# A change to a kernel

A Trainium2 kernel in Tile for eight cores. Each change is traced through the code before it is run; then its result is given, and at the end why.

## The inputs

From the reference program:

~~~python
D_MODEL = 2048
BATCH = 1
SEQ = 1024
DEPTH = 1
D_MIX = D_MODEL
POOL_WIDTH = D_MIX // 2
N_POOL_GROUPS = 4
POOL_GROUP_WIDTH = POOL_WIDTH // N_POOL_GROUPS
POOL_WINDOWS = (2, 4, 8, 16)
ATTN_WIDTH = D_MIX - POOL_WIDTH
HEAD_DIM = 128
N_HEADS = ATTN_WIDTH // HEAD_DIM
N_KV_HEADS = 2
HEAD_GROUP = N_HEADS // N_KV_HEADS
IDX_HEADS = 16
IDX_DIM = 64
TOPK_MAX = 256
ATTN_BLOCK = 128
N_BUCKETS = 32
MAX_DISTANCE = 128
N_GROUPS = 4
EXPERTS_PER_GROUP = 8
N_EXPERTS = N_GROUPS * EXPERTS_PER_GROUP
TOPK_EXPERTS = 2
D_EXPERT = D_MODEL // 4
MOE_BLOCK = 128
EPS = 1e-6
NEG_INF = -1e30
P_IN = (POOL_WIDTH + N_HEADS * HEAD_DIM + 2 * N_KV_HEADS * HEAD_DIM
        + IDX_HEADS * IDX_DIM + IDX_DIM + IDX_HEADS)
kernel_name = "hybrid_pool_dsa_hmoe_block"
_drawn_inputs = setup_float32
def setup_float32(seed: int = 0) -> dict:
    key = jax.random.key(0)
    ks = jax.random.split(key, 20)
    f32 = jnp.float32
    nrm = lambda k, shape, sc: jax.random.normal(k, shape, f32) * sc
    return {
        "x": nrm(ks[0], (BATCH, SEQ, D_MODEL), 1.0),
        "c": nrm(ks[1], (BATCH, D_MODEL), 1.0),
        "w_ada": nrm(ks[2], (DEPTH, D_MODEL, 6 * D_MODEL), 0.5 * D_MODEL ** -0.5),
        "b_ada": nrm(ks[3], (DEPTH, 6 * D_MODEL), 0.02),
        "g_mix": 1.0 + nrm(ks[4], (DEPTH, D_MODEL), 0.05),
        "w_in": nrm(ks[5], (DEPTH, D_MODEL, P_IN), D_MODEL ** -0.5),
        "w_pool": nrm(ks[6], (DEPTH, N_POOL_GROUPS, POOL_GROUP_WIDTH, POOL_GROUP_WIDTH), POOL_GROUP_WIDTH ** -0.5),
        "pool_scale": 1.0 + nrm(ks[7], (DEPTH, POOL_WIDTH), 0.1),
        "rel_bias": nrm(ks[8], (N_BUCKETS, N_HEADS), 0.5),
        "w_out": nrm(ks[9], (DEPTH, D_MIX, D_MODEL), D_MIX ** -0.5),
        "g_ffn": 1.0 + nrm(ks[10], (DEPTH, D_MODEL), 0.05),
        "w_group": nrm(ks[11], (DEPTH, D_MODEL, N_GROUPS), D_MODEL ** -0.5),
        "b_group": nrm(ks[12], (DEPTH, N_GROUPS), 0.01),
        "w_router": nrm(ks[13], (DEPTH, D_MODEL, N_EXPERTS), D_MODEL ** -0.5),
        "b_router": nrm(ks[14], (DEPTH, N_EXPERTS), 0.01),
        "w_gate": nrm(ks[15], (DEPTH, N_EXPERTS, D_MODEL, D_EXPERT), D_MODEL ** -0.5),
        "w_up": nrm(ks[16], (DEPTH, N_EXPERTS, D_MODEL, D_EXPERT), D_MODEL ** -0.5),
        "w_down": nrm(ks[17], (DEPTH, N_EXPERTS, D_EXPERT, D_MODEL), D_EXPERT ** -0.5),
        "g_final": 1.0 + nrm(ks[18], (D_MODEL,), 0.05),
    }
def setup_float32(seed=0):
    import zlib
    import numpy as np
    out = dict(_drawn_inputs(seed))
    spreads = {}
    factors = {'g_mix': 3.957, 'rel_bias': 4.409, 'g_ffn': 3.101, 'b_group': 8.0, 'b_router': 8.0}
    for name, (base, spread) in spreads.items():
        noise = np.random.default_rng([zlib.crc32(name.encode()), seed]).standard_normal(out[name].shape)
        drawn = base * np.exp(spread * noise) if base else spread * noise
        out[name] = __import__('jax').numpy.asarray(drawn.astype(out[name].dtype))
    for name, factor in factors.items():
        out[name] = (out[name] * factor).astype(out[name].dtype)
    return out
def setup_inputs():
    return {k: jnp.asarray(v).astype(jnp.bfloat16) for k, v in setup_float32(0).items()}
~~~

## The kernel

This version passes the check below. Parts that the changes do not touch are left out, as marked.

~~~python
import math
from contextlib import ExitStack
import numpy as np
import ml_dtypes
import concourse.bass as bass
from concourse import mybir
from concourse.libnrt import (
    PhysicalAddress,
    get_dma_mask_from_physical,
    logical_to_physical_core_id,
)
from concourse.kernels.custom_comms.mesh import (
# ... lines 13 to 15 left out
BF = mybir.dt.bfloat16
# ... lines 17 to 27 left out
NEG = -1e30
TOPK = 256
N_BISECT = 14
MP = [(0, 256), (256, 512), (768, 512), (1280, 512), (1792, 256)]
# ... lines 32 to 34 left out
def input_shard_spec():
    return {
        "x": (None, CORES, None),
        "c": (None, CORES),
        "w_ada": (None, CORES, None),
        "w_gate": (None, CORES, None, None),
        "w_up": (None, CORES, None, None),
# ... lines 42 to 48 stand in the diff
    b = np.where(d < 16, d, large)
    return (np.arange(32)[:, None] == b[None, :]).astype(bf16)
def _pool_tables():
    tab = np.zeros((8, 128, 4, 2, 128), np.float32)
    t = np.arange(128)
    for pid in range(8):
        for g, w in enumerate((2, 4, 8, 16)):
            cnt = np.minimum(128 * pid + t + 1, w).astype(np.float32)
            inv = (np.float32(1) / cnt).astype(np.float32)
            win = (t[:, None] <= t[None, :]) & (t[:, None] > t[None, :] - w)
            W = (win * inv[None, :] - np.eye(128, dtype=np.float32))[::-1]
            tab[pid, :, g, 0] = W
            if pid > 0:
                rel = -1 - np.arange(16)
                P = (rel[:, None] > t[None, :] - w) * inv[None, :]
                tab[pid, 16 * (pid - 1):16 * pid, g, 1] = P
    return tab.reshape(8, 128, 4 * 2 * 128).astype(np.float16)
def kernel(tc, ins, outs):
    with tc.manual_schedule(engines={mybir.EngineType.PE, mybir.EngineType.SP}):
        emit(tc, ins, outs)
def emit(tc, ins, outs):
    nc = tc.nc
    V, S, PE, G, SP = nc.vector, nc.scalar, nc.tensor, nc.gpsimd, nc.sync
# ... lines 72 to 76 left out
    d_oh = nc.inline_tensor(_bucket_onehot(), name="k_oh")
# ... lines 78 to 85 left out
    pid = nc.partition_id()
    def dbg(name, ap):
        if DBG is None:
            return
        t = nc.dram_tensor("dbg_" + name, list(ap.shape), ap.dtype)
        G.dma_start(out=t[:], in_=ap)
    def after(inst, *deps):
        for d in deps:
            tc.add_manual_dep(inst.ins, d.ins.name, mybir.DependencyInfo(
                mybir.DependencyClass.Sync, mybir.DependencyReason.DATA), reason="issue order")
        return inst
    with tc.sbuf_pool(name="w", bufs=5) as wp, tc.sbuf_pool(name="p", bufs=1) as pool, ExitStack() as late, \
            tc.psum_pool(name="ps", bufs=2) as psb, tc.psum_pool(name="ps2", bufs=4) as pss, \
            tc.tile_pool(name="dr", bufs=1, space=bass.MemoryType.DRAM) as dr:
        def T(shape, dt, name, bufs=1, tag=None):
            return pool.tile(shape, dt, name=name, tag=tag or name, bufs=bufs)
# ... lines 102 to 105 left out
        def A1(shape, dt, name, bufs=1, tag=None):
            return pool1.tile(shape, dt, name=name, tag=tag or name, bufs=bufs)
        def A(shape, dt, name, bufs=1, tag=None):
            return cur[0].tile(shape, dt, name=name, tag=tag or name, bufs=bufs)
        def f4k(shape, dt, name):
            return A1(shape, dt, name, bufs=4, tag="f4k")
        def W(name, second=False):
            return wpools[1 if second else 0].tile([128, 8192], BF, name=name, tag="w")
        def PB(name, shape=(128, 1024), dt=F32):
            return psb.tile(list(shape), dt, name=name, tag="big")
        def PS(name, shape=(128, 512), dt=F32):
            return pss.tile(list(shape), dt, name=name, tag="sm")
# ... lines 118 to 136 left out
        S.dma_start(out=cT[:], in_=ins["c"][0].rearrange("(k p) -> p k", p=128), allow_slow_non_contiguous=True)
# ... lines 138 to 140 left out
        S.dma_start(out=pidc[:], in_=d_pid[bass.ds(pid, 1)].rearrange("o p f -> (o p) f"))
        identf, antif = pidc[:, 32:160], pidc[:, 160:288]
        bias_rows = T([128, 128], BF, "bias_rows")
        G.dma_start(out=bias_rows[0:96, :], in_=ins["b_ada"][0].rearrange("(r f) -> r f", f=128))
        G.dma_start(out=bias_rows[96:112, :], in_=ins["g_mix"][0].rearrange("(r f) -> r f", f=128))
        G.dma_start(out=bias_rows[112:128, :], in_=ins["g_ffn"][0].rearrange("(r f) -> r f", f=128))
        cb = T([128, 512], BF, "cb")
        S.dma_start(out=cb[:], in_=d_cbf[:])
        ident, J, triu_t, ones_t = (cb[:, i * 128:(i + 1) * 128] for i in range(4))
        wa = {}
        def load_ada(s, *deps):
# ... lines 152 to 154 left out
            for h in range(4):
                c0 = s * 4096 + h * 1024
# ... lines 157 to 165 left out
        V.tensor_copy(out=cf[:], in_=cT[:])
        ce = T([128, 2], F32, "ce")
        V.tensor_scalar(out=ce[:], in0=cf[:], scalar1=-1.0, scalar2=80.0, op0=ALU.mult, op1=ALU.min)
        S.activation(out=ce[:], in_=ce[:], func=ACT.Exp)
        V.tensor_scalar(out=ce[:], in0=ce[:], scalar1=1.0, scalar2=None, op0=ALU.add)
        V.reciprocal(out=ce[:], in_=ce[:])
        sil = T([128, 2], F32, "sil")
        V.tensor_tensor(out=sil[:], in0=cf[:], in1=ce[:], op=ALU.mult)
        silb = T([128, 2, 2], BF, "silb")
        V.tensor_copy(out=silb[:, :, 0], in_=sil[:])
        V.tensor_tensor(out=silb[:, :, 1], in0=sil[:], in1=silb[:, :, 0], op=ALU.subtract)
        modT = T([128, 96], F32, "modT")
        def mod_section(slot0, nslots, mid=None):
# ... lines 179 to 191 left out
            c0 = slot0 * 32
# ... lines 193 to 221 left out
        S.activation(out=xn, in_=xb[:], func=ACT.Square, accum_out=ss1[:])
# ... lines 223 to 238 left out
        V.scalar_tensor_tensor(out=a1[:], in0=modT[:, 16:32], scalar=1.0, in1=bT[:, 96:112], op0=ALU.add, op1=ALU.mult)
# ... lines 240 to 254 left out
        def proj_steps(ps, wv, n, act_t, cut=16, cs=slice(None)):
# ... lines 256 to 295 left out
        for _ in range(16):
            next(c0_steps)
        psB = proj(wB_t[:], 80, "psB")
        kif = A1([128, 144], F32, "kif")
        kif_i = S.copy(out=kif[:, 0:64], in_=psB[:, 0:64])
        S.copy(out=kif[:, 64:144], in_=psB[:, 0:80])
        wi = kif[:, 128:144]
        for _ in range(8):
            next(c0_steps)
        psKi = PS("psKi", (128, 128))
        PE.transpose(psKi[:], kif[:, 0:128], antif)
        payi = A1([128, 256], BF, "payi")
        S.copy(out=payi[:, 0:128], in_=psKi[:])
        V.tensor_tensor(out=payi[:, 128:256], in0=psKi[:], in1=payi[:, 0:128], op=ALU.subtract)
        kvi = A1([128, 8, 256], BF, "kvi", tag="kvi")
# ... lines 311 to 318 stand in the diff
        after(G.dma_start(out=poolw[:].rearrange("p a b c -> p (a b c)"),
                          in_=d_pool[bass.ds(pid, 1)].rearrange("o p f -> (o p) f")), kif_i)
        wpool = A1([128, 4, 2, 256], BF, "wpool")
        after(G.dma_start(out=wpool[:], in_=ins["w_pool"][0].rearrange("g (k p) d -> p g k d", p=128)), kif_i)
        psc_r = T([8, 128], BF, "psc_r")
        after(G.dma_start(out=psc_r[:], in_=ins["pool_scale"][0].rearrange("(r f) -> r f", f=128)), kif_i)
        wr = T([128, 16, 36], BF, "wr")
        after(G.dma_start(out=wr[:, :, 0:4], in_=ins["w_group"][0].rearrange("(k p) n -> p k n", p=128),
                          allow_slow_non_contiguous=True), kif_i)
        after(G.dma_start(out=wr[:, :, 4:36], in_=ins["w_router"][0].rearrange("(k p) n -> p k n", p=128),
                          allow_slow_non_contiguous=True), kif_i)
        rbb = T([128, 36], BF, "rbb")
        after(G.dma_start(out=rbb[:, 0:4], in_=ins["b_group"][0:1, :].to_broadcast([128, 4])), kif_i)
        after(G.dma_start(out=rbb[:, 4:36], in_=ins["b_router"][0:1, :].to_broadcast([128, 32])), kif_i)
        qin = f4k([128, 16, 2, 64], BF, "qin")
        qiT = A1([128, 16, 128], BF, "qiT")
        def qi_evac(ps, half):
# ... lines 336 to 348 left out
        S.activation(out=awi[:], in_=wi, func=ACT.Abs)
        S.activation(out=swi[:], in_=wi, func=ACT.Sign)
# ... lines 351 to 354 left out
        G.tensor_tensor(out=h16[:], in0=hhi[:], in1=hlo[:], op=ALU.add)
# ... lines 356 to 362 left out
        def kv_exchange(pay, vhl, kf):
            psV = PS("psV")
            PE.matmul(psV[:], lhsT=J, rhs=vhl[:], start=True, stop=True)
            S.copy(out=pay[:, 512:1024], in_=psV[:])
# ... lines 367 to 369 left out
            kT = f4k([128, 256], F32, "kT")
            payv = pay[:, 0:512].rearrange("p (a two b) -> p a two b", a=2, two=2)
            S.copy(out=payv[:, :, 0, :], in_=psK[:].rearrange("p (a b) -> p a b", a=2))
            S.copy(out=kT[:], in_=psK[:])
            G.tensor_tensor(out=payv[:, :, 1, :], in0=kT[:].rearrange("p (a b) -> p a b", a=2), in1=payv[:, :, 0, :],
                            op=ALU.subtract)
            tile_mesh_allgather_device(tc, kvt[:], pay[:], "R p f -> S p R f", replica_groups=RG, stream="kvt")
        def work():
            psA = PS("psA")
            yield from proj_steps(psA, wA, 512, (hhi, hlo))
            pay = A1([128, 1024], BF, "pay")
            kf = f4k([128, 512], F32, "kf")
            S.copy(out=kf[:], in_=psA[:])
# ... lines 383 to 394 stand in the diff
                for m, _ in enumerate(proj_steps(ps, wG[half], 512, (h16,))):
                    if half == 0 and m == 12:
                        kv_exchange(pay, vhl, kf)
                    yield
                S.copy(out=u16[:, half * 512:(half + 1) * 512], in_=ps[:])
            tile_mesh_allgather_device(tc, halo[:], u16[0:16], "R p f -> S (R p) f", replica_groups=RG, stream="halo")
            qf = f4k([128, 1024], F32, "qf")
            for half in range(2):
# ... lines 403 to 411 stand in the diff
                    PE.transpose(ps[:, j * 128:(j + 1) * 128], qf[:, (q + j) * 128:(q + j + 1) * 128], identf)
                hv = qhi[:, q:q + 4, :].rearrange("p a b -> p (a b)")
# ... lines 414 to 433 stand in the diff
            V.tensor_tensor(out=wrs[:, 1], in0=wrf[:], in1=wrs[:, 0], op=ALU.subtract)
            V.tensor_copy(out=g2b[:, 0], in_=modT[:, 80:96])
            V.tensor_tensor(out=g2b[:, 1], in0=modT[:, 80:96], in1=g2b[:, 0], op=ALU.subtract)
            shb = T([128, 2, 16], BF, "shb")
            V.tensor_copy(out=shb[:, 0], in_=sh2)
            V.tensor_tensor(out=shb[:, 1], in0=sh2, in1=shb[:, 0], op=ALU.subtract)
            psc_l = PS("ps_lgc", (128, 36))
            for i in range(2):
                for k in range(16):
# ... lines 443 to 453 stand in the diff
            for _ in range(n):
                if next(filler, 0) == 0:
                    return False
            return True
        psC1 = PS("psC1")
        c1_steps = proj_steps(psC1, wC[1], 512, (hhi, hlo))
        for n, _ in enumerate(c1_steps):
# ... lines 461 to 463 left out
        score = A1([128, 1024], F32, "score")
        keyf = f4k([128, 1024], F32, "keyf")
        G.iota(keyf[:], pattern=[[1, 1024]], base=0, channel_multiplier=0, allow_small_or_imprecise_dtypes=True)
        for h in range(16):
            if h == 3:
                qi_transposes(1)
            ps = PB(f"ps_sc{h}")
# ... lines 471 to 475 left out
            rl = f4k([128, 1024], F32, f"rl{h}")
            S.activation(out=rl[:], in_=ps[:], func=ACT.Relu, scale=awi[:, h:h + 1])
            if h == 0:
                V.tensor_scalar(out=score[:], in0=rl[:], scalar1=swi[:, 0:1], scalar2=None, op0=ALU.mult)
            else:
                V.scalar_tensor_tensor(out=score[:], in0=rl[:], scalar=swi[:, h:h + 1], in1=score[:],
# ... lines 482 to 488 stand in the diff
            V.tensor_reduce(out=lo_t[:], in_=score[:], axis=X, op=ALU.min)
            V.tensor_scalar(out=keyf[:], in0=keyf[:], scalar1=pidc[:, 0:1], scalar2=NEG, op0=ALU.is_gt, op1=ALU.mult)
            V.tensor_tensor(out=score[:], in0=score[:], in1=keyf[:], op=ALU.add)
            V.tensor_reduce(out=hi_t[:], in_=score[:], axis=X, op=ALU.max)
            cntj = f4k([128, 1024], F32, "cntj")
# ... lines 494 to 497 left out
            V.tensor_tensor(out=hi_t[:], in0=hi_t[:], in1=lo_t[:], op=ALU.subtract)
            V.tensor_scalar(out=wid[:], in0=pidc[:, 2:3 + N_BISECT], scalar1=hi_t[:], scalar2=None, op0=ALU.mult)
            V.tensor_tensor(out=mid[:], in0=lo_t[:], in1=wid[:, 0:1], op=ALU.add)
            yield
            for it in range(N_BISECT):
                w1 = wid[:, it + 1:it + 2]
                V.tensor_scalar(out=cntj[:], in0=score[:], scalar1=mid[:], scalar2=0.0, op0=ALU.is_ge, op1=ALU.add,
# ... lines 505 to 510 left out
            V.tensor_scalar(out=cntj[:], in0=score[:], scalar1=mid[:], scalar2=0.0, op0=ALU.is_ge, op1=ALU.add,
                            accum_out=cnt[:])
            low = f4k([128, 1024], F32, "low")
            V.scalar_tensor_tensor(out=low[:], in0=cntj[:], scalar=2 * NEG, in1=score[:], op0=ALU.mult, op1=ALU.add)
# ... lines 515 to 517 left out
            for j in range(8):
                V.memset(idx8[:, j:j + 1], float(TOPK - 1 - j))
            e8 = T([128, 8], F32, "e8")
            thr = T([128, 1], F32, "thr")
            last_cnt = V.tensor_scalar(out=cnt[:], in0=cnt[:], scalar1=float(TOPK - 8), scalar2=None, op0=ALU.max)
            V.tensor_scalar(out=e8[:], in0=idx8[:], scalar1=cnt[:], scalar2=None, op0=ALU.is_equal)
            V.tensor_tensor(out=e8[:], in0=e8[:], in1=m8[:], op=ALU.mult)
            V.tensor_reduce(out=thr[:], in_=e8[:], axis=X, op=ALU.add)
            few = T([128, 1], F32, "few")
# ... lines 527 to 533 stand in the diff
            next(tk_steps, None)
# ... lines 535 to 541 stand in the diff
        psc = T([128, 8], F32, "psc")
        V.tensor_copy(out=psc[:], in_=psP[:])
        pth = A1([128, 8, 128], F16, "pth", tag="qiT")
        def pool_windows():
            for half in range(2):
                ps = PS(f"ps_pool{half}")
                for j in range(4):
                    ct = half * 4 + j
                    g = ct // 2
                    o = ps[:, j * 128:(j + 1) * 128]
                    cs = slice(ct * 128, ct * 128 + 128)
                    PE.matmul(o, lhsT=u16[:, cs], rhs=poolw[:, g, 0, :], start=True, stop=False)
                    PE.matmul(o, lhsT=halo[:, cs], rhs=poolw[:, g, 1, :], start=False, stop=True)
                S.copy(out=pth[:, half * 4:half * 4 + 4, :].rearrange("p a b -> p (a b)"), in_=ps[:])
        def pool_project():
            for half in range(2):
                ps = PS(f"ps_wp{half}")
                for j in range(4):
                    ct = half * 4 + j
# ... lines 561 to 565 left out
                for j in range(4):
                    V.tensor_scalar(out=mix[:, half * 4 + j, :], in0=ps[:, j * 128:(j + 1) * 128],
                                    scalar1=psc[:, half * 4 + j:half * 4 + j + 1], scalar2=None, op0=ALU.mult)
        of = A([128, 1024], F32, "of")
        ident16 = T([128, 128], F16, "ident16")
# ... lines 571 to 579 stand in the diff
                kh.append(kvt[:, 4 * b:4 * b + 4, g * 256:g * 256 + 128])
                kl.append(kvt[:, 4 * b:4 * b + 4, g * 256 + 128:g * 256 + 256])
            o = [ps[:, b * 512:(b + 1) * 512] for b in range(2)]
            for b in range(2):
                PE.matmul(o[b], lhsT=qhi[:, h, :], rhs=kh[b], start=True, stop=False)
# ... lines 585 to 591 stand in the diff
            S.activation(out=P[:], in_=ps[:], func=ACT.Exp, scale=-1.0, bias=nm[:], accum_out=sm[:])
            V.reciprocal(out=sm[:], in_=sm[:])
            return P, sm
        def att_pt(h, P):
            pt = PS(f"pt{h}", (128, 1024), F16)
            for j in range(8):
                PE.transpose(pt[:, j * 128:(j + 1) * 128], P[:, j * 128:(j + 1) * 128], ident16[:])
            ph = A([128, 8, 128], F16, f"ph{h}", tag="ph", bufs=2)
            phf = ph[:].rearrange("p a b -> p (a b)")
            S.copy(out=phf[:, 0:384], in_=pt[:, 0:384])
# ... lines 602 to 626 left out
        wpools.append(late.enter_context(tc.sbuf_pool(name="w2", bufs=3, side="right", reuse_waits="tile")))
        wx, wts = {}, {}
        def load_w(name, e, second, *deps):
# ... lines 630 to 632 left out
            bulk2(v, ins[name][0, e].rearrange("(k p) n -> p k n", p=128), n, first=deps)
# ... lines 634 to 639 left out
            phs[h - 1] = att_pt(h - 1, Ps[h - 1][0])
            if h == 6:
                o_transpose(0)
        att_pv(6, phs[6], Ps[6][1])
        phs[7] = att_pt(7, Ps[7][0])
# ... lines 645 to 656 stand in the diff
        nmm = [0]
        psr = PS("psr", (128, 36))
        def x1_transposes(k0, n):
            pt = PS(f"ps_x1T{k0}")
            c = slice(0, n * 128)
            for j in range(n):
                PE.transpose(pt[:, j * 128:(j + 1) * 128], x1[:, (k0 + j) * 128:(k0 + j + 1) * 128], identf)
            th = A([128, 4, 128], BF, f"th{k0}", tag="th", bufs=2)
            tl = A([128, 4, 128], BF, f"tl{k0}", tag="tl", bufs=2)
            thf = th[:].rearrange("p a b -> p (a b)")
            S.copy(out=thf[:, c], in_=pt[:, c])
            V.tensor_tensor(out=tl[:].rearrange("p a b -> p (a b)")[:, c], in0=pt[:, c], in1=thf[:, c], op=ALU.subtract)
            return th, tl
        def router_mm(k0, n, tt):
            th, tl = tt
            for l_, w_ in ((th, 0), (th, 1), (tl, 0)):
                for j in range(n):
                    PE.matmul(psr[:], lhsT=l_[:, j, :], rhs=wrs[:, w_, k0 + j, :], start=(nmm[0] == 0),
                              stop=(nmm[0] == 47))
# ... lines 676 to 688 stand in the diff
            c0 = q * 512 + o
            ps = PS(f"ps_wo{i}")
            for m, _ in enumerate(proj_steps(ps, wouts[q], n, (mix,), 16, slice(o, o + n))):
                if i == 0 and m == 5:
# ... lines 693 to 698 stand in the diff
                    router_mm(*prev, tt)
            residual(ps, c0, n, i)
            prev = (c0 // 128, n // 128)
            if o + n == 512:
                cs = slice(q * 512, (q + 1) * 512)
                if q < 3:
                    G.tensor_copy(out=x1b[:, cs], in_=x1[:, cs])
                else:
                    G.tensor_copy(out=x1b[:, c0 - o:c0], in_=x1[:, c0 - o:c0])
                    S.copy(out=x1b[:, c0:c0 + n], in_=x1[:, c0:c0 + n])
                if q < 3:
# ... lines 710 to 723 stand in the diff
        r2 = rsqrt(sst[:], "2")
        lg = T([128, 36], F32, "lg")
        V.scalar_tensor_tensor(out=lg[:], in0=psr[:], scalar=r2[:], in1=lgc[:], op0=ALU.mult, op1=ALU.add)
        gm = T([128, 1], F32, "gm")
        V.tensor_reduce(out=gm[:], in_=lg[:, 0:4], axis=X, op=ALU.max, negate=True)
        ohn = T([128, 4], F32, "ohn")
        V.tensor_scalar(out=ohn[:], in0=lg[:, 0:4], scalar1=gm[:], scalar2=0.0, op0=ALU.add, op1=ALU.is_lt)
        elm = T([128, 4, 8], F32, "elm")
        V.scalar_tensor_tensor(out=elm[:], in0=ohn[:].unsqueeze(2).to_broadcast([128, 4, 8]), scalar=NEG,
                               in1=lg[:, 4:36].rearrange("p (g e) -> p g e", g=4), op0=ALU.mult, op1=ALU.add)
        elmf = elm[:].rearrange("p g e -> p (g e)")
        e_top = T([128, 8], F32, "e_top")
        V.max(out=e_top[:], in_=elmf)
        sel = T([128, 32], BF, "sel")
        V.tensor_scalar(out=sel[:], in0=elmf, scalar1=e_top[:, 1:2], scalar2=None, op0=ALU.is_ge)
# ... lines 739 to 747 left out
        pg = T([128, 1], F32, "pg")
        S.activation(out=gex[:], in_=lg[:, 0:4], func=ACT.Exp, bias=gm[:], accum_out=pg[:])
        ge_e = T([128, 32], F32, "ge_e")
        e2 = T([128, 1], F32, "e2")
        S.activation(out=e2[:], in_=e_top[:, 1:2], func=ACT.Exp, bias=nm1[:])
        S.activation(out=ge_e[:], in_=elmf, func=ACT.Exp, bias=nm1[:])
        V.tensor_scalar(out=e2[:], in0=e2[:], scalar1=1.0, scalar2=pg[:], op0=ALU.add, op1=ALU.mult)
        V.reciprocal(out=e2[:], in_=e2[:])
        gates = T([128, 8, 5], F32, "gates")
        V.tensor_copy(out=gates[:, :, 4:5], in_=r2[:].unsqueeze(1).to_broadcast([128, 8, 1]))
        gates_i = V.scalar_tensor_tensor(out=gates[:, :, 0:4], in0=ge_e[:].rearrange("p (a b) -> p a b", a=8), scalar=e2[:],
                               in1=sel[:].rearrange("p (a b) -> p a b", a=8), op0=ALU.mult, op1=ALU.mult)
# ... lines 760 to 765 left out
        wu2_steps = bulk2_steps(wx["w_up", 2], ins["w_up"][0, 2].rearrange("(k p) n -> p k n", p=128), 16,
                                each=(gdeps.pop(0) for _ in range(3)))
        next(wu2_steps)
        next(wu2_steps)
        prow = pidc[:, 1:2]
        slot_i = T([128, 128], I32, "slot_i")
        G.iota(slot_i[:], pattern=[[1, 128]], base=1, channel_multiplier=0)
        slotf = T([128, 128], BF, "slotf")
        G.tensor_copy(out=slotf[:], in_=slot_i[:])
        if CAP < 128:
# ... lines 776 to 782 stand in the diff
            si = V.tensor_tensor(out=scan[i + 1][:, 4:12, :], in0=scan[i][:, 4:12, :], in1=scan[i][:, k:k + 8, :], op=ALU.add)
        psd = PS("psd", (128, 32))
        mskf = msk.rearrange("p a b -> p (a b)")
        PE.matmul(psd[:], lhsT=triu_t, rhs=mskf, start=True, stop=False)
        PE.matmul(psd[:], lhsT=ones_t, rhs=scan[3][:, 4:12, :].rearrange("p a b -> p (a b)"), start=False, stop=True)
# ... lines 788 to 791 left out
        V.scalar_tensor_tensor(out=posf, in0=psd[:], scalar=1.0, in1=mskf, op0=ALU.add, op1=ALU.mult)
        G.tensor_copy(out=info[:, :, :, 2], in_=gall)
        G.tensor_tensor(out=info[:, :, :, 3], in0=gall, in1=info[:, :, :, 2], op=ALU.subtract)
        r2s = gall5[:, :, 4:5].to_broadcast([128, 8, 4])
        G.tensor_copy(out=info[:, :, :, 4], in_=r2s)
        info_i = G.tensor_tensor(out=info[:, :, :, 5], in0=r2s, in1=info[:, :, :, 4], op=ALU.subtract)
# ... lines 798 to 801 left out
        def overflow(bigs, small):
# ... lines 803 to 806 left out
            xg, oneh = sv(0, 2048), sv(4096, 1024).rearrange("p (b s) -> p b s", b=8)
# ... lines 808 to 812 left out
            oi = T([128, 4], F32, "oi")
            o_tok, o_dst = T([128, 1], U32, "o_tok"), T([128, 1], U32, "o_dst")
            o_t, o_e = T([128, 1], F32, "o_t"), T([128, 1], F32, "o_e")
            wv16 = [b_.rearrange("p (k n) -> p k n", k=16) for b_ in bigs]
            wv4 = bigs[0].rearrange("p (k n) -> p k n", k=4)
            with tc.If(most > CAP):
                with tc.For_i(0, 4, 1) as e:
                    V.tensor_copy(out=posr[:].unsqueeze(2), in_=pos[:, :, bass.ds(e, 1)])
                    V.tensor_copy(out=o_inf[:].unsqueeze(2), in_=info[:, :, bass.ds(e, 1), :])
                    n_e = nc.values_load(cnt_i[:, bass.ds(e, 1)], engines=engines, min_val=0, max_val=1024)
                    with tc.For_i(CAP, n_e, CAP):
                        V.tensor_scalar(out=posr[:], in0=posr[:], scalar1=float(CAP), scalar2=None, op0=ALU.subtract)
                        G.dma_start(out=wv16[0], in_=ins["w_gate"][0, bass.ds(e, 1)].rearrange("o (k p) n -> p (o k) n", p=128))
                        for b in range(8):
                            V.tensor_scalar(out=oneh[:, b, :], in0=slotf[:], scalar1=posr[:, b:b + 1], scalar2=None,
                                            op0=ALU.is_equal)
                        ps = PS("ps_oi", (128, 6))
                        for b in range(8):
# ... lines 831 to 842 stand in the diff
                        for q in range(0, 16, 8):
                            pt = PS(f"ps_ox{q}", (128, 1024), BF)
                            for j in range(8):
                                PE.transpose(pt[:, j * 128:(j + 1) * 128], xg[:, (q + j) * 128:(q + j + 1) * 128], ident)
                            for j in range(8):
                                V.tensor_scalar(out=ht[:, q + j, :], in0=pt[:, j * 128:(j + 1) * 128],
                                                scalar1=a2[:, q + j:q + j + 1], scalar2=sh2[:, q + j:q + j + 1],
                                                op0=ALU.mult, op1=ALU.add)
                        for i in range(2):
# ... lines 852 to 854 left out
                            if i == 0:
                                S.activation(out=sg, in_=ps[:], func=ACT.Silu)
                                G.dma_start(out=wv4, in_=ins["w_down"][0, bass.ds(e, 1)].rearrange("o (k p) n -> p (o k) n", p=128))
                            else:
                                V.tensor_tensor(out=at, in0=ps[:], in1=sg, op=ALU.mult)
# ... lines 860 to 863 left out
                        for q, (c0, n) in enumerate(MP):
# ... lines 865 to 868 left out
                            V.scalar_tensor_tensor(out=ys[q], in0=ps[:, 0:n], scalar=oi[:, 1:2],
                                                   in1=gt2b[:, c0:c0 + n], op0=ALU.mult, op1=ALU.mult)
                            G.indirect_dma_start(out=d_T[q][:], out_offset=bass.IndirectOffsetOnAxis(ap=o_dst[:, 0:1], axis=0),
                                                 in_=ys[q], in_offset=None, compute_op=ALU.add)
        def dispatch(e, *deps):
            oneh = A([128, 8, 128], BF, f"oneh{e}", tag="oneh", bufs=2)
            for b in range(8):
                oi = V.tensor_scalar(out=oneh[:, b, :], in0=slotf[:], scalar1=pos[:, b, e:e + 1], scalar2=None,
                                     op0=ALU.is_equal)
                if b == 0:
                    after(oi, *deps)
            ps = PS(f"ps_inf{e}", (128, 6))
            ps2 = PS(f"ps_rg{e}", (128, 4)) if e == 0 else ps[:, 2:6]
            for c in ((slice(0, 2), slice(2, 6)) if e == 0 else (slice(0, 6),)):
                for b in range(8):
                    PE.matmul(ps2[:] if c.start else ps[:, c], lhsT=oneh[:, b, :], rhs=info[:, b, e, c], start=(b == 0),
                              stop=(b == 7))
                if c.start == 0:
# ... lines 887 to 907 stand in the diff
            xg, rst = d[0], d[3]
            if e == 0:
                V.tensor_scalar(out=xg[:], in0=xg[:], scalar1=rst, scalar2=None, op0=ALU.mult)
            else:
                after(S.mul(out=xg[:], in_=xg[:], mul=rst), ht_last[e - 1])
            ht = A([128, 16, 128], BF, f"ht{e}", tag="ht", bufs=2)
            for q in range(0, 16, 8):
                ps = PS(f"ps_xg{e}_{q}", (128, 1024), BF)
                for j in range(8):
                    PE.transpose(ps[:, j * 128:(j + 1) * 128], xg[:, (q + j) * 128:(q + j + 1) * 128], ident)
                for j in range(8):
                    k = q + j
                    o, i_ = ht[:, k, :], ps[:, j * 128:(j + 1) * 128]
                    if q == 0:
                        ht_last[e] = S.activation(out=o, in_=i_, func=ACT.Identity, scale=a2[:, k:k + 1], bias=sh2[:, k:k + 1])
# ... lines 923 to 949 left out
        def down(e, q, ps=None, fs=range(4)):
            wd, dst_u, gat = wx["w_down", e], disp[e][1], disp[e][2]
            c0, n = MP[q]
# ... lines 953 to 996 left out
        for _ in downs(2):
# ... lines 998 to 1005 left out
        for q in downs(3):
            c0, n = MP[q]
# ... lines 1008 to 1013 left out
        for q, (c0, n) in enumerate(MP):
            cs = slice(c0, c0 + n)
# ... lines 1016 to 1022 left out
        V.tensor_reduce(out=sst3[:], in_=ss3[:], axis=X, op=ALU.add)
# ... lines 1024 to 1028 left out
        for cs in cols:
            V.scalar_tensor_tensor(out=fin[:, cs], in0=x2[:, cs], scalar=r3[:], in1=gfb[:, cs], op0=ALU.mult, op1=ALU.mult)
        with tc.collective(replica_groups=RG, shared_outs=every, sems=5, stream="out") as cc:
            for arm in tc.SwitchCoreId([mybir.EngineType.Pool, mybir.EngineType.SP]):
# ... lines 1033 to 1035 left out
                for q in range(5):
                    cc.remote_dma(every[q][:, rank, :], fin[:, cols[q]], remote_sem=cc.sems[q],
                                  pid=to.pnc, routing_id=to.rid,
# ... lines 1039 to 1046 left out
~~~

## The check

Each version is built for the chip and then run in the instruction-level simulator with its race detector on. The run must end, and the outputs must be finite and agree with the reference within bounds. A version can fail by a data race, a semaphore race, a deadlock, NaN or inf, wrong values, a read of memory that it has not written, or a refusal by the build. The simulator fills memory that was never written with NaN and refuses most reads of bytes that still belong to an earlier tile. Tile gives a tile its slot at its first write; tiles of one tag take their slots in the order in which the code first writes them, while other ready work may be reordered; a deadlock over slots is found when the kernel is built.

## Change 1, to the kernel above

~~~diff
--- before.py
+++ after.py
@@ -42,7 +42,7 @@
         "w_down": (None, CORES, None, None),
     }
 def _bucket_onehot():
-    d = np.maximum(1023 - np.arange(2048), 0)
+    d = np.maximum(255 - np.arange(384), 0)
     rf = np.maximum(d, 1).astype(np.float32)
     large = 16 + (np.log(rf / np.float32(16)) / np.float32(math.log(8.0)) * np.float32(16)).astype(np.int32)
     large = np.minimum(large, 31)
@@ -311,8 +311,10 @@
         tile_mesh_allgather_device(tc, kvi[:], payi[:], "R p f -> S p R f", replica_groups=RG, stream="kvi")
         for _ in c0_steps:
             pass
-        oh = A1([32, 1152], BF, "oh", tag="oh")
-        after(G.dma_start(out=oh[:], in_=d_oh[:, bass.ds(896 - 128 * pid, 1152)]), kif_i)
+        oh = A1([32, 384], BF, "ohb")
+        after(G.dma_start(out=oh[:], in_=d_oh[:]), kif_i)
+        farb = T([128, 8], BF, "farb")
+        after(G.dma_start(out=farb[:], in_=ins["rel_bias"][31:32, :].to_broadcast([128, 8])), kif_i)
         relb = T([32, 8], BF, "relb")
         after(G.dma_start(out=relb[:], in_=ins["rel_bias"][:]), kif_i)
         poolw = A1([128, 4, 2, 128], F16, "poolw")
@@ -383,12 +385,14 @@
             vhl = f4k([128, 512], BF, "vhl")
             S.copy(out=vhl[:, 0:256], in_=psA[:, 256:512])
             G.tensor_tensor(out=vhl[:, 256:512], in0=kf[:, 256:512], in1=vhl[:, 0:256], op=ALU.subtract)
-            gbias = f4k([8, 1152], BF, "gbias")
-            for q in range(3):
-                pg = PS(f"ps_gb{q}")
-                PE.matmul(pg[0:8, 0:384], lhsT=relb[:], rhs=oh[:, q * 384:(q + 1) * 384], start=True, stop=True)
-                S.copy(out=gbias[:, q * 384:(q + 1) * 384], in_=pg[0:8, 0:384])
+            gbias = f4k([8, 384], BF, "gbias")
+            pg = PS("ps_gb")
+            PE.matmul(pg[0:8, 0:384], lhsT=relb[:], rhs=oh[:], start=True, stop=True)
+            S.copy(out=gbias[:], in_=pg[0:8, 0:384])
             G.dma_start(out=d_g[:], in_=gbias[:])
+            G.tensor_copy(out=far[:], in_=farb[:])
+            base = d_g[0:1, 0:1]
+            G.dma_start(out=near[:], in_=bass.AP(base.tensor, base.offset, [[1, 128], [384, 8], [1, 256]]))
             yield
             for half in range(2):
                 ps = PS(f"psG{half}")
@@ -403,9 +407,9 @@
                 ps = PS(f"psE{half}")
                 yield from proj_steps(ps, wE[half], 512, (hhi, hlo))
                 S.mul(out=qf[:, half * 512:(half + 1) * 512], in_=ps[:], mul=float(128 ** -0.5))
-                for _ in range(3 if half == 0 else 0):
-                    next(m1)
-                    yield
+            for _ in range(3):
+                next(m1)
+                yield
             for q in range(0, 8, 4):
                 ps = PS(f"psqT{q}")
                 for j in range(4):
@@ -414,20 +418,24 @@
                 S.copy(out=hv, in_=ps[:])
                 lo_of(qlo[:, q:q + 4, :].rearrange("p a b -> p (a b)"), ps[:], hv, f"qf{q}")
                 yield
-        d_g = dr.tile([8, 1152], BF, name="d_g")
+        d_g = dr.tile([8, 384], BF, name="d_g")
+        far = T([128, 8], F32, "far")
+        near = A([128, 8, 256], BF, "near")
         a2 = T([128, 16], F32, "a2")
         sh2 = modT[:, 48:64]
-        d_gt = dr.tile([1, 2048], F32, name="d_gt")
+        g1b = T([128, 2, 16], BF, "g1b")
+        def row_over_partitions(ps, hl, k0, n):
+            for j in range(n):
+                for i in range(2):
+                    PE.matmul(ps[:, j * 128:(j + 1) * 128], lhsT=hl[:, i, k0 + j:k0 + j + 1].to_broadcast([128, 128]),
+                              rhs=ident, start=(i == 0), stop=(i == 1))
         g2b = T([128, 2, 16], BF, "g2b")
         wrs = T([128, 2, 16, 36], BF, "wrs")
         lgc = T([128, 36], F32, "lgc")
         def late_mod():
             V.scalar_tensor_tensor(out=a2[:], in0=modT[:, 64:80], scalar=1.0, in1=bT[:, 112:128], op0=ALU.add, op1=ALU.mult)
-            psg = PS("ps_gt", (16, 128))
-            PE.transpose(psg[:], modT[:, 32:48], identf)
-            gtr = T([16, 128], F32, "gtr")
-            V.tensor_copy(out=gtr[:], in_=psg[:])
-            G.dma_start(out=d_gt[0].rearrange("(r f) -> r f", f=128), in_=gtr[:])
+            V.tensor_copy(out=g1b[:, 0], in_=modT[:, 32:48])
+            V.tensor_tensor(out=g1b[:, 1], in0=modT[:, 32:48], in1=g1b[:, 0], op=ALU.subtract)
             wrf = f4k([128, 16, 36], F32, "wrf")
             V.tensor_tensor(out=wrf[:], in0=wr[:], in1=a2[:].unsqueeze(2).to_broadcast([128, 16, 36]), op=ALU.mult)
             S.copy(out=wrs[:, 0], in_=wrf[:])
@@ -443,11 +451,6 @@
                     PE.matmul(psc_l[:], lhsT=shb[:, i, k:k + 1].to_broadcast([128, 128]), rhs=wr[:, k, :],
                               start=(i == 0 and k == 0), stop=(i == 1 and k == 15))
             V.tensor_tensor(out=lgc[:], in0=psc_l[:], in1=rbb[:], op=ALU.add)
-        def load_bias(h):
-            t = A([128, 1024], BF, f"bnat{h}", tag="bnat", bufs=2)
-            base = d_g[h:h + 1, 0:1]
-            G.dma_start(out=t[:], in_=bass.AP(base.tensor, base.offset, [[1, 128], [1, 1024]]))
-            return t
         m1 = mod_section(1, 2)
         filler = work()
         def fill(n):
@@ -482,7 +485,9 @@
                                        op0=ALU.mult, op1=ALU.add)
             fill(1)
         dbg("score", score[:])
-        M = A([128, 1024], BF, "M")
+        Mp = A([128, 1152], BF, "M")
+        G.memset(Mp[:, 0:128], 0.0)
+        M = Mp[:, 128:1152]
         def top_k():
             hi_t = T([128, 1], F32, "hi_t")
             lo_t = T([128, 1], F32, "lo_t")
@@ -527,7 +532,7 @@
             after(V.tensor_scalar(out=few[:], in0=pidc[:, 0:1], scalar1=float(TOPK), scalar2=NEG / 2, op0=ALU.is_lt,
                                   op1=ALU.mult), last_cnt)
             V.tensor_scalar(out=thr[:], in0=thr[:], scalar1=few[:], scalar2=NEG / 2, op0=ALU.add, op1=ALU.max)
-            V.tensor_scalar(out=M[:], in0=score[:], scalar1=thr[:], scalar2=NEG, op0=ALU.is_lt, op1=ALU.mult)
+            V.tensor_scalar(out=M, in0=score[:], scalar1=thr[:], scalar2=NEG, op0=ALU.is_lt, op1=ALU.mult)
         tk_steps = top_k()
         more = True
         while more:
@@ -535,7 +540,7 @@
             more = fill(7)
         for _ in tk_steps:
             pass
-        dbg("M", M[:])
+        dbg("M", M)
         mix = T([128, 16, 128], F16, "mix")
         psP = PS("ps_psc", (128, 8), BF)
         PE.transpose(psP[:], psc_r[:], ident[0:8, 0:8])
@@ -571,9 +576,12 @@
         G.tensor_copy(out=ident16[:], in_=identf)
         def att_scores(h):
             g = h // 4
-            bnat = load_bias(h)
-            bm = A([128, 1024], BF, f"bm{h}", tag="bm", bufs=2)
-            (V if h < 2 else G).tensor_tensor(out=bm[:], in0=bnat[:], in1=M[:], op=ALU.add)
+            eng = V if h < 2 else G
+            bmp = A([128, 1152], BF, f"bm{h}", tag="bm", bufs=2)
+            bm = bmp[:, 128:1152]
+            near_keys = bass.ds(128 * pid, 256)
+            eng.tensor_scalar(out=bm, in0=M, scalar1=far[:, h:h + 1], scalar2=None, op0=ALU.add)
+            eng.tensor_tensor(out=bmp[:, near_keys], in0=near[:, h, :], in1=Mp[:, near_keys], op=ALU.add)
             ps = PB(f"ps_s{h}")
             kh, kl = [], []
             for b in range(2):
@@ -585,7 +593,7 @@
                 PE.matmul(o[b], lhsT=qhi[:, h, :], rhs=kl[b], start=False, stop=False)
                 PE.matmul(o[b], lhsT=qlo[:, h, :], rhs=kh[b], start=False, stop=True)
             nm = T([128, 1], F32, f"nm{h}", tag="nm", bufs=2)
-            V.tensor_tensor_reduce(out=ps[:], in0=ps[:], in1=bm[:], scale=-1.0, scalar=3e38, op0=ALU.add, op1=ALU.min,
+            V.tensor_tensor_reduce(out=ps[:], in0=ps[:], in1=bm, scale=-1.0, scalar=3e38, op0=ALU.add, op1=ALU.min,
                                    accum_out=nm[:])
             P = A([128, 1024], F16, f"P{h}", tag="P", bufs=2)
             sm = T([128, 1], F32, f"sm{h}", tag="smx", bufs=2)
@@ -645,12 +653,14 @@
         dbg("of", of[:])
         ph2.close()
         cur[0] = late.enter_context(tc.sbuf_pool(name="pb", bufs=1, reuse_waits="tile"))
-        gt1b = A([128, 2048], F32, "gt1b", tag="gtb")
-        G.dma_start(out=gt1b[:], in_=d_gt[0:1, :].to_broadcast([128, 2048]))
         x1 = A([128, 2048], F32, "x1")
         x1b = A([128, 2048], BF, "x1b")
         ss2 = T([128, 5], F32, "ss2")
         d_xn = dr.tile([1024, 2048], BF, name="d_xn")
+        xgs = {}
+        for i in range(2):
+            xgs[i] = A([128, 2048], BF, f"xg{i}", tag="xg", bufs=2)
+            G.memset(xgs[i][:], 0.0)
         load_w("w_gate", 1, False)
         load_w("w_up", 1, False)
         load_w("w_gate", 2, False)
@@ -676,13 +686,14 @@
                     nmm[0] += 1
         def residual(ps, c0, n, i):
             cs = slice(c0, c0 + n)
-            V.tensor_tensor(out=x1[:, cs], in0=ps[:, 0:n], in1=gt1b[:, cs], op=ALU.mult)
+            V.tensor_tensor(out=x1[:, cs], in0=ps[:, 0:n], in1=gt1p[c0 // 1024][:, c0 % 1024:c0 % 1024 + n], op=ALU.mult)
             V.tensor_tensor(out=x1[:, cs], in0=x1[:, cs], in1=xb[:, cs], op=ALU.add)
             sq = A([128, 512], BF, f"sq{i}", tag="y", bufs=5)
             S.activation(out=sq[:, 0:n], in_=x1[:, cs], func=ACT.Square, accum_out=ss2[:, i:i + 1])
         def send_rows(q):
             cs = slice(q * 512, (q + 1) * 512)
             tile_mesh_allgather_device(tc, d_xn[:, cs], x1b[:, cs], "R p c -> S (R p) c", replica_groups=RG, stream=f"xn{q}")
+        gt1p = []
         pieces = [(0, 0, 512), (1, 0, 512), (2, 0, 512), (3, 0, 256), (3, 256, 256)]
         prev = None
         for i, (q, o, n) in enumerate(pieces):
@@ -693,6 +704,9 @@
                     att_pv(7, phs[7], Ps[7][1])
                 if i == 0 and m == 11:
                     o_transpose(4)
+                    for j in range(2):
+                        gt1p.append(PB(f"gt1_{j}"))
+                        row_over_partitions(gt1p[j], g1b, 8 * j, 8)
                 if i and m == (8 if n == 512 else 14):
                     tt = x1_transposes(*prev)
                 if i and m == (14 if n == 512 else 15):
@@ -710,14 +724,10 @@
                     send_rows(q)
         dbg("x1", x1[:])
         router_mm(*prev, x1_transposes(*prev))
-        gt2b = A([128, 2048], F32, "gt2b", tag="gtb")
+        gt2b = A([128, 2048], F32, "gt2b")
         for q in range(4):
             ps = PS(f"ps_gt2{q}")
-            for j in range(4):
-                for i in range(2):
-                    PE.matmul(ps[:, j * 128:(j + 1) * 128],
-                              lhsT=g2b[:, i, 4 * q + j:4 * q + j + 1].to_broadcast([128, 128]), rhs=ident,
-                              start=(i == 0), stop=(i == 1))
+            row_over_partitions(ps, g2b, 4 * q, 4)
             S.copy(out=gt2b[:, q * 512:(q + 1) * 512], in_=ps[:])
         sst = T([128, 1], F32, "sst")
         V.tensor_reduce(out=sst[:], in_=ss2[:], axis=X, op=ALU.add)
@@ -776,7 +786,7 @@
             G.memset(slotf[:, CAP:], -4096.0)
         info = T([128, 8, 4, 6], BF, "info")
         for b in range(8):
-            G.memset(info[:, b, :, 1], float(128 * b))
+            G.memset(info[:, b, :, 1], float(128 * b - 4096))
         G.tensor_copy(out=info[:, :, :, 0], in_=prow.unsqueeze(2).to_broadcast([128, 8, 4]))
         for i in range(3):
             k = 4 - (1 << i)
@@ -831,12 +841,15 @@
                             PE.matmul(ps[:], lhsT=oneh[:, b, :], rhs=o_inf[:, b, :], start=(b == 0), stop=(b == 7))
                         V.tensor_reduce(out=oi[:, 0:3], in_=ps[:].rearrange("p (a two) -> p a two", two=2), axis=X,
                                         op=ALU.add)
-                        V.tensor_copy(out=o_tok[:], in_=oi[:, 0:1])
-                        V.tensor_scalar(out=o_e[:], in0=oi[:, 1:2], scalar1=0.0, scalar2=None, op0=ALU.is_equal)
-                        V.scalar_tensor_tensor(out=o_t[:], in0=prow, scalar=1024.0, in1=o_e[:], op0=ALU.add, op1=ALU.mult)
-                        V.tensor_tensor(out=o_dst[:], in0=o_t[:], in1=oi[:, 0:1], op=ALU.add)
+                        V.tensor_scalar(out=o_tok[:], in0=oi[:, 0:1], scalar1=4096.0, scalar2=None, op0=ALU.add)
+                        V.tensor_scalar(out=o_e[:], in0=oi[:, 0:1], scalar1=0.0, scalar2=None, op0=ALU.is_equal)
+                        V.scalar_tensor_tensor(out=o_t[:], in0=prow, scalar=-3072.0, in1=o_e[:], op0=ALU.add, op1=ALU.mult)
+                        V.scalar_tensor_tensor(out=o_dst[:], in0=o_t[:], scalar=4096.0, in1=oi[:, 0:1], op0=ALU.add,
+                                               op1=ALU.add)
+                        G.memset(xg, 0.0)
                         gi = G.indirect_dma_start(out=xg, out_offset=None, in_=d_xn[:],
-                                                  in_offset=bass.IndirectOffsetOnAxis(ap=o_tok[:, 0:1], axis=0))
+                                                  in_offset=bass.IndirectOffsetOnAxis(ap=o_tok[:, 0:1], axis=0),
+                                                  bounds_check=1023, oob_is_err=False)
                         after(G.dma_start(out=wv16[1], in_=ins["w_up"][0, bass.ds(e, 1)].rearrange(
                             "o (k p) n -> p (o k) n", p=128)), gi)
                         V.tensor_scalar(out=xg, in0=xg, scalar1=oi[:, 2:3], scalar2=None, op0=ALU.mult)
@@ -887,21 +900,22 @@
                     tokf = T([128, 1], F32, f"tokf{e}", tag="tokf", bufs=4)
                     V.tensor_reduce(out=tokf[:], in_=ps[:, 0:2], axis=X, op=ALU.add)
                     tok_u = T([128, 1], U32, f"toku{e}", tag="toku", bufs=4)
-                    V.tensor_copy(out=tok_u[:], in_=tokf[:])
-                    xg = A([128, 2048], BF, f"xg{e}", tag="xg", bufs=2)
+                    V.tensor_scalar(out=tok_u[:], in0=tokf[:], scalar1=4096.0, scalar2=None, op0=ALU.add)
+                    xg = xgs.pop(e, None) or A([128, 2048], BF, f"xg{e}", tag="xg", bufs=2)
                     gi = G.indirect_dma_start(out=xg[:], out_offset=None, in_=d_xn[:],
-                                              in_offset=bass.IndirectOffsetOnAxis(ap=tok_u[:, 0:1], axis=0))
+                                              in_offset=bass.IndirectOffsetOnAxis(ap=tok_u[:, 0:1], axis=0),
+                                              bounds_check=1023, oob_is_err=False)
                     if e == 0:
                         after(gi, info_i)
             inf = T([128, 2], F32, f"inf{e}", tag="inf", bufs=4)
             V.tensor_reduce(out=inf[:], in_=ps2[:, 0:4].rearrange("p (a two) -> p a two", two=2), axis=X, op=ALU.add)
             gat, rst = inf[:, 0:1], inf[:, 1:2]
             emp = T([128, 1], F32, f"emp{e}", tag="emp", bufs=2)
-            V.tensor_scalar(out=emp[:], in0=gat, scalar1=0.0, scalar2=None, op0=ALU.is_equal)
+            V.tensor_scalar(out=emp[:], in0=tokf[:], scalar1=0.0, scalar2=None, op0=ALU.is_equal)
             dst = T([128, 1], F32, f"dst{e}", tag="dst", bufs=2)
-            V.scalar_tensor_tensor(out=dst[:], in0=prow, scalar=1024.0, in1=emp[:], op0=ALU.add, op1=ALU.mult)
+            V.scalar_tensor_tensor(out=dst[:], in0=prow, scalar=-3072.0, in1=emp[:], op0=ALU.add, op1=ALU.mult)
             dst_u = T([128, 1], U32, f"dstu{e}", tag="dstu", bufs=4)
-            di = V.tensor_tensor(out=dst_u[:], in0=dst[:], in1=tokf[:], op=ALU.add)
+            di = V.scalar_tensor_tensor(out=dst_u[:], in0=dst[:], scalar=4096.0, in1=tokf[:], op0=ALU.add, op1=ALU.add)
             return xg, dst_u, gat, rst, gi, di
         ht_last = {}
         def gather(e, d):
~~~

### Trace

1. Hunks in order.
- Bucket table: 2048 columns become 384, with `d = 255 - i`.
- `oh` is [32,384] under tag `ohb`; new `farb` comes from `rel_bias` row 31.
- `gbias` is [8,384] with one matmul; `far` and `near` are filled in `work()`.
- The three `next(m1)` calls move behind both `psE` halves.
- `d_gt` goes; `g1b` and `row_over_partitions` arrive; `load_bias` goes.
- `M` becomes columns 128:1152 of `Mp`.
- `att_scores` builds `bm` from `far`, then overwrites 256 columns at `128 * pid`.
- `gt1b` in SBUF goes; `xgs` holds two zeroed tiles of tag `xg`.
- `residual` reads `gt1p`, two PSUM tiles of tag `big`; `gt2b` has its own tag.
- `info[..., 1]` is shifted by -4096; the gathers gain `bounds_check=1023, oob_is_err=False`.

2. Does the window give the right distance? The old offset `896 - 128 * pid` gave d = 127 + 128·pid - p - key. In the new window, key = 128·pid + j - 128, so d must be 255 - p - j. `near` reads `d_g` at p + j with `d = 255 - i`, which is the same. The largest index is 127 + 255 = 382, below 384.

3. Is bucket 31 right for all far keys? The nearest key left of the window is 128·pid - 129, so d = 256 - p, at least 129 at p = 127. There 16 + 16·ln(129/16)/ln 8 exceeds 32 and is clamped to 31. Keys right of the window lie in the future. They carry NEG in `M`, because `thr` is at least NEG/2, so `far` changes nothing there.

4. Window ends. For pid 0 it covers 0:256, whose first half of `Mp` is zeroed by `G.memset(Mp[:, 0:128], 0.0)`. For pid 3 it covers 384:640, and for pid 7 896:1152, the tile's end. `bm` is wholly written by the `far` instruction. Both writes are on one engine and Tile orders the overlap. `far` is F32 and SBUF, a legal pointer scalar for either engine. GpSimd touches no PSUM here. How `pid` reaches the Vector queue is in unseen builder code, so no finding rests on it.

5. `d_g` is written from `gbias` and then read by the `near` DMA. Both go through the tile `d_g`, so Tile waits for the write; the removed loads used the same kind of pattern. `near` and `far` are named before `filler = work()` is advanced. The read pattern has 128 × 8 × 256 elements and matches `near`.

6. Moved `m1`: its three steps still run before the q transposes. `late_mod`'s call is left out, so its distance from `m1` cannot be checked here. No printed line shows a reader of `modT[:, 32:64]` passing ahead of it.

7. `gt1p`: each `PB` tile is 4096 bytes, two banks. Piece j writes columns 128j to 128j+127, inside one bank; j = 0, 3, 7 start at bytes 0, 1536, 3584. Each group goes from start to stop before the next start. A later start clears only bits, and data of finished pieces stays. The values are `g1b[:, i, k]` broadcast against `ident`, giving the gate row as high plus low part. Of the two `big` slots, the first stays held to the residual of piece 1 and the second to the last residual; beside these the printed lines in that loop allocate `PS` tiles only. Piece 4 reads c0 = 1792, tile 1, columns 768:1024. The order of filling is sound, since m = 11 of piece 0 precedes its residual.

8. Operand places in the residual: `V.tensor_tensor(out=x1[:, cs], in0=ps[:, 0:n], in1=gt1p[c0 // 1024][...])`. `ps` is `PS(f"ps_wo{i}")` and `gt1p` comes from `PB`, so both tensor inputs are PSUM. The Trainium skill's PSUM page says a VectorE instruction may take at most one tensor input from PSUM, and that the second of two is read as zeros without an error. Then `x1` would be `xb` alone and the mixing branch would vanish. The removed line had `gt1b` in SBUF. This is a fault in the instruction. By the page it raises nothing, so it would show as wrong outputs at the end, unless the build checks it.

9. Token arithmetic. `128 * b - 4096` is a multiple of 128 with at most 32 steps, exact in bf16. A filled slot sums to between -4096 and -3073, never zero. Adding 4096 gives the token 0 to 1023. An empty slot has an all-zero one-hot column, so `tokf` is 0 and the index is 4096, beyond 1023. Its destination is (prow - 3072) + 4096 = prow + 1024, as before. The overflow path has the same sums and zeroes `xg` before its gather.

10. What do skipped rows of `xg` hold? For e = 0 and 1, `xgs.pop(e, None)` returns tiles that `G.memset(xgs[i][:], 0.0)` filled, so skipped rows are zeros written under the same tile. For e = 2 the pop gives None and `A([128, 2048], BF, f"xg{e}", tag="xg", bufs=2)` makes a new tile in a slot of the two. Its only writer before use is the indirect gather, which skips index 4096. The hunk prints `dispatch` here without another write. The same holds for e = 3.

11. Are there empty slots there? 1024 tokens choose 2 experts each: 2048 entries over 32 experts, 64 on average against 128 rows. The experts with e = 2 or 3 on eight cores have 16 × 128 = 2048 rows; all could be full only if the other 16 experts got nothing. If CAP is below 128, `slotf[:, CAP:]` is -4096 and rows beyond CAP never match. Empty rows are practically certain.

12. Who reads them? `gather` runs `S.mul(out=xg[:], in_=xg[:], mul=rst)` over all 128 rows for e > 0. For e = 2 the skipped rows still hold the bytes of an earlier tile of the tag. They are finite and `rst` is 0, so arithmetic alone would be harmless. The check, however, refuses a read of bytes that still belong to an earlier tile. Before the change every row was written, since an empty slot fetched token 0.

13. Ranking. The residual comes earlier in the program, but by the skill's account it is silent and would be seen only in the final comparison. The read of `xg2` stops the run when `gather(2, ...)` executes. The expected first failure is therefore the stale read. A build check on the two PSUM inputs would come before it, and a simulator that counts the whole gather target as written would leave only the residual.

Verdict before the run: it reads memory that it has not written, or goes out of bounds (chance of passing: 27 in 100).

### Result

The version was refused by the build.

~~~text
AssertionError: tensor_tensor: in0 and in1 cannot both be in PSUM; an instruction reads at most one non-scalar input from PSUM (copy one to SBUF first)
~~~

## Trying a fix

Step 8 found this fault. The refused `tensor_tensor` is the product in `residual`: `in0` is `ps`, a `PS` tile, and `in1` is `gt1p`, a `PB` tile. Copying `ps` into `x1` leaves one PSUM input and keeps the gate row out of SBUF.

~~~diff
--- before.py
+++ after.py
@@ -687,5 +687,6 @@
         def residual(ps, c0, n, i):
             cs = slice(c0, c0 + n)
-            V.tensor_tensor(out=x1[:, cs], in0=ps[:, 0:n], in1=gt1p[c0 // 1024][:, c0 % 1024:c0 % 1024 + n], op=ALU.mult)
+            S.copy(out=x1[:, cs], in_=ps[:, 0:n])
+            V.tensor_tensor(out=x1[:, cs], in0=x1[:, cs], in1=gt1p[c0 // 1024][:, c0 % 1024:c0 % 1024 + n], op=ALU.mult)
             V.tensor_tensor(out=x1[:, cs], in0=x1[:, cs], in1=xb[:, cs], op=ALU.add)
             sq = A([128, 512], BF, f"sq{i}", tag="y", bufs=5)
~~~

The product now has one SBUF and one PSUM input, and the F32 copy changes no value. Tile orders the copy, product and sum through `x1`, with no new tile or space. The build can then go on to what the refusal hid. The main risk is `xg2` and `xg3`: rows skipped by their gathers may be refused as bytes of `xg0` and `xg1`. That risk is about even with a pass. Chance of passing: 45 in 100.

The patched version passed the check.

The pass confirms that one PSUM input per product satisfies the build, and that no fault behind the refusal fails this check; the patched version was not run on a chip. The patch cures the fault for the check and keeps the gate row in PSUM. It gives up the direct read of `ps`: each of the five pieces gains a ScalarE copy that the product waits for.

## Why change 1 failed

An instruction reads at most one non-scalar input from PSUM. The rule is in the message, and the Trainium skill's PSUM page has the same limit for VectorE. It is applied while the instruction is emitted, so the first call of `residual` already meets it. Before the change `in1` was `gt1b`, an SBUF tile filled by DMA from `d_gt`, and only `ps` lay in PSUM.

On a chip. The build refuses this version, so no program exists and nothing reaches a chip.

The trace in hindsight. Step 8 found the instruction and the limit, but step 13 went wrong: "by the skill's account it is silent and would be seen only in the final comparison". The page describes what the hardware does with such an instruction, and from that alone it does not follow that a builder accepts it. An operand rule that depends only on memory spaces is visible when the instruction is emitted, so a refusal ranks before any read in the simulator. The step named the build check as an exception and still forecast a read of unwritten memory.

Step 13 also says "The read of `xg2` stops the run when `gather(2, ...)` executes", and that is false. The patched version leaves every `xg` line as the change wrote it and passes, so for e = 2 and 3 the partial gather did not fail the check. Steps 10 and 11 hold: the gather skips rows there. Steps 12 and 13 assumed that the check refuses the read of the skipped rows as another tile's bytes; why the check accepts them was not run separately, and the printed lines do not show it.

Step 7 is right that the second `big` slot stays held to the last residual. The same holds in the patched version, and the pass shows that it causes no deadlock over slots.

To carry over. When an SBUF operand is replaced by a PSUM tile, check the memory of the other tensor input of every VectorE instruction that reads it, and forecast a build refusal if both are in PSUM, ahead of any fault that needs a run.
